# A change to a kernel

A Trainium2 kernel in raw Bass. Each change is traced through the code before it is run; then its result is given, and at the end why.

## The inputs

From the reference program:

~~~python
D_MODEL = 1024
BATCH = 1
SEQ = 256
DEPTH = 2
CHUNK = 64
N_HEADS = 16
HEAD_DIM = 64
IDX_HEADS = 8
IDX_DIM = 64
TOPK_MAX = 256
A_QBLOCK = 64
B_QBLOCK = 128
ROPE_THETA = 10000.0
D_FF = 2816
N_EXPERTS = 8
TOP_K = 2
RMS_EPS = 1e-6
kernel_name = "yoco_dsa_fox_moe_trunk"
_drawn_inputs = setup_inputs
def setup_inputs(seed: int = 0) -> dict:
    key = jax.random.key(seed)
    ks = jax.random.split(key, 20)
    n_a = DEPTH // 2
    n_b = DEPTH - n_a
    n_dense = (DEPTH + 1) // 2
    n_moe = DEPTH // 2
    hd = N_HEADS * HEAD_DIM
    a_in_width = 3 * hd + IDX_HEADS * IDX_DIM + IDX_DIM + IDX_HEADS
    out_scale = (2.0 * DEPTH) ** -0.5
    def w(k, shape, fan_in, extra=1.0):
        return jax.random.normal(k, shape, jnp.float32) * (fan_in ** -0.5) * extra
    def gain(k, shape):
        return 1.0 + 0.02 * jax.random.normal(k, shape, jnp.float32)
    return {
        "x": jax.random.normal(ks[0], (BATCH, SEQ, D_MODEL), jnp.float32),
        "a_norm": gain(ks[1], (n_a, D_MODEL)),
        "a_w_in": w(ks[2], (n_a, D_MODEL, a_in_width), D_MODEL),
        "a_w_out": w(ks[3], (n_a, hd, D_MODEL), hd, out_scale),
        "kv_norm": gain(ks[4], (D_MODEL,)),
        "w_kv": w(ks[5], (D_MODEL, 2 * hd + N_HEADS), D_MODEL),
        "b_f": 3.0 + 0.5 * jax.random.normal(ks[6], (N_HEADS,), jnp.float32),
        "b_norm": gain(ks[7], (n_b, D_MODEL)),
        "b_w_q": w(ks[8], (n_b, D_MODEL, hd), D_MODEL),
        "b_w_out": w(ks[9], (n_b, hd, D_MODEL), hd, out_scale),
        "ffn_norm": gain(ks[10], (DEPTH, D_MODEL)),
        "dense_w_gate_up": w(ks[11], (n_dense, D_MODEL, 2 * D_FF), D_MODEL),
        "dense_w_down": w(ks[12], (n_dense, D_FF, D_MODEL), D_FF, out_scale),
        "moe_router": w(ks[13], (n_moe, D_MODEL, N_EXPERTS), D_MODEL),
        "moe_w_gate_up": w(ks[14], (n_moe, N_EXPERTS, D_MODEL, 2 * D_FF), D_MODEL),
        "moe_w_down": w(ks[15], (n_moe, N_EXPERTS, D_FF, D_MODEL), D_FF, out_scale),
        "final_norm": gain(ks[16], (D_MODEL,)),
    }
def setup_inputs(seed=0):
    import zlib
    import numpy as np
    out = dict(_drawn_inputs(seed))
    spreads = {}
    factors = {'kv_norm': 3.601, 'b_norm': 8.0, 'final_norm': 2.862}
    for name, (base, spread) in spreads.items():
        noise = np.random.default_rng([zlib.crc32(name.encode()), seed]).standard_normal(out[name].shape)
        drawn = base * np.exp(spread * noise) if base else spread * noise
        out[name] = __import__('jax').numpy.asarray(drawn.astype(out[name].dtype))
    for name, factor in factors.items():
        out[name] = (out[name] * factor).astype(out[name].dtype)
    return out
~~~

## The kernel

This version passes the check below. Parts that the changes do not touch are left out, as marked.

~~~python
from contextlib import ExitStack
import numpy as np
import concourse.bass as bass
from concourse import mybir
F32 = mybir.dt.float32
F32R = mybir.dt.float32r
I32 = mybir.dt.int32
ALU = mybir.AluOpType
ACT = mybir.ActivationFunctionType
AX_X = mybir.AxisListType.X
P = 128
SEQ = 256
D = 1024
HEADS = 16
HD = 64
IDX_HEADS = 8
F = 2816
EXPERTS = 8
CHUNK = 64
TOPK = 64
EPS = 1e-6
T = SEQ // P
KC = D // P
FB = F // 256
HALF = 512
UNIT = 4 * HALF
A_TAIL = HD + IDX_HEADS
LOG = P + SEQ
BLOCKS = [
# ... lines 30 to 32 left out
    ("copy_q", 0), ("copy_q", 1),
    ("res", 0), ("res", 1),
    ("router", 0),
# ... lines 36 to 41 stand in the diff
    return before + (FFN_UNITS if b >= 10 else 0)
# ... lines 43 to 53 stand in the diff
    for b, (kind, _) in enumerate(BLOCKS):
        if kind in WIDTH and first_unit(b) == u:
            return KC * WIDTH[kind]
# ... lines 57 to 59 left out
def down_unit(b, blocks=FB):
# ... lines 61 to 68 left out
    def __init__(self, sem, n=0):
        self.sem, self.n = sem, n
    def by(self, instruction, k=1):
# ... lines 72 to 74 left out
def trunk(nc, x, pre_stream, moe_stream, gain_cols, final_norm, b_f, consts, out):
    with ExitStack() as ctx:
        def sb(name, shape, dt=F32):
            return ctx.enter_context(nc.sbuf_tensor(name, shape, dt))
        def sem(name):
            return ctx.enter_context(nc.semaphore(name))
# ... lines 81 to 88 left out
        xhat = sb("xhat", [P, T, D])
        scratch = sb("scratch", [P, 2304])
        cst = sb("cst", [P, 5 * P + LOG + 4 * HD])
        score = sb("score", [P, LOG])
        masks = sb("masks", [P, LOG])
        gains = sb("gains", [P, 5 * KC])
        bf_rows = sb("bf_rows", [P, HEADS])
        small = sb("small", [P, 480])
        flag = sb("flag", [P, 1], I32)
# ... lines 98 to 108 stand in the diff
        prob = scratch[:, 2 * LOG:4 * LOG].rearrange("p (b n) -> p b n", b=2)
        probT = scratch[:, 4 * LOG:6 * LOG].rearrange("p (b n) -> p b n", b=2)
        silu = scratch[:, 0:512].rearrange("p (b n) -> p b n", b=2)
        hid = scratch[:, 512:1024].rearrange("p (b n) -> p b n", b=2)
# ... lines 113 to 116 left out
        ident = cst[:, 0:P]
# ... lines 118 to 122 left out
        cos = cst[:, 5 * P + LOG:5 * P + LOG + 2 * HD].rearrange("p (t n) -> p t n", t=T)
        sin = cst[:, 5 * P + LOG + 2 * HD:5 * P + LOG + 4 * HD].rearrange("p (t n) -> p t n", t=T)
        neg_fT = sb("neg_fT", [P, SEQ])
# ... lines 126 to 130 left out
        ssq, ms, std, rstd = part(10), part(10), part(10), part(10)
        wi = part(16).rearrange("p (t n) -> p t n", t=T)
        top8 = part(16).rearrange("p (t n) -> p t n", t=T)
        row_max, neg_max, row_sum, row_inv, full_max = part(32), part(32), part(32), part(32), part(32)
        fz = part(32).rearrange("p (t n) -> p t n", t=T)
        fa, fe, fl, lf = part(32), part(32), part(32), part(32)
        f_tok = part(32).rearrange("p (t n) -> p t n", t=T)
        r_in = row_max[:, 0:28].rearrange("p (t n) -> p t n", t=T)
# ... lines 139 to 143 left out
        gate = fe[:, 0:16].rearrange("p (t n) -> p t n", t=T)
        slot = fl[:, 0:16].rearrange("p (t n) -> p t n", t=T)
# ... lines 146 to 152 stand in the diff
        spread_turned, spread_hi, spread_lo = sem("spread_turned"), sem("spread_hi"), sem("spread_lo")
        tile0_done, evict_dve, evict_act = sem("tile0_done"), sem("evict_dve"), sem("evict_act")
        rope_cos, rope_done, block_turned, turned_out = sem("rope_cos"), sem("rope_done"), sem("block_turned"), sem("turned_out")
        index_key_copy = sem("index_key_copy")
        index_done, relu_done, score_step = sem("index_done"), sem("relu_done"), sem("score_step")
        mask_made = sem("mask_made")
# ... lines 159 to 165 stand in the diff
        route_step, route_exp, route_cum = sem("route_step"), sem("route_exp"), sem("route_cum")
        pick_made, gathered, token_hi, token_lo = sem("pick_made"), sem("gathered"), sem("token_hi"), sem("token_lo")
        gate_picked, scattered = sem("gate_picked"), sem("scattered")
        shifted = sem("shifted")
        h_final, gain_landed, out_made, stored = sem("h_final"), sem("gain_landed"), sem("out_made"), sem("stored")
# ... lines 171 to 183 left out
        for kind, _ in BLOCKS:
            for t in range(T):
# ... lines 186 to 188 left out
                else:
                    n_dve += 1
                    block_evict.append((evict_dve, n_dve))
# ... lines 192 to 197 stand in the diff
            return T * ROPING.index(b) + t + 1
# ... lines 199 to 205 stand in the diff
            else:
# ... lines 207 to 209 left out
        def units_of(b):
            n = 1 if BLOCKS[b][0] in WIDTH else 2
            return range(first_unit(b), first_unit(b) + n)
# ... lines 213 to 218 stand in the diff
                s, _ = raw_slot(u)
                src = pre_stream[u, :, 0:words] if u < PRE else moe_stream[u - PRE, :, :]
                sp.dma_start(raw_at(s, words), src).then_inc(landed[s], 16)
# ... lines 222 to 232 stand in the diff
                load(u)
            for m in range(RING):
                if m < RING_PRE:
                    split_done(max(v for v in range(PRE) if v % RING_PRE == m) + 1)
                elif m == RING_PRE:
                    sp.wait_ge(pv_done, 2 * HEADS)
                load(PRE + m)
            def stream(first, last, back):
                with sp.Fori(first, last) as j:
                    for s in range(RING):
                        split_done(j * RING + (PRE - RING + s + 1))
                        sp.dma_start(raw_at(s, UNIT), moe_stream[j * RING + (s - back)]).then_inc(landed[s], 16)
# ... lines 245 to 255 left out
        def _(act):
            def hi(u):
                s, n = raw_slot(u)
                words = words_of(u)
                act.wait_ge(landed[s], 16 * n)
                if u >= SPLIT:
                    act.wait_ge(used, u - (SPLIT - 1))
                nc.scalar.activation(w_hi[:, u % SPLIT, 0:words], raw_at(s, words), ACT.Copy).then_inc(hi_made, 1)
            def norm(n):
                for t in range(T):
                    nc.scalar.activation(xhat[:, t, :], h[:, t, :], ACT.Square,
                                         accum_out=ssq[:, 2 * n + t:2 * n + t + 1]).then_inc(squares, 1)
# ... lines 268 to 280 stand in the diff
            def turn_out(b):
                kind, c = BLOCKS[b]
                for t in range(T):
# ... lines 284 to 310 stand in the diff
                        use(u)
                    if b - 1 in bs and b - 1 in TURNING:
                        turn_out(b - 1)
                    after_block(b)
                    if b == 3:
                        for i in range(IDX_HEADS):
                            act.wait_ge(index_done, i + 1)
                            if i >= 2:
                                act.wait_ge(score_step, 2 * (i - 1))
                            nc.scalar.activation(relu[:, i % 2, :], ps[:, 6 + i % 2, 0:LOG], ACT.Relu).then_inc(relu_done, 1)
# ... lines 321 to 327 stand in the diff
                        if n >= 2:
                            act.wait_ge(probs_turned, g - 1)
                        for t, cols in ((0, slice(0, P)), (1, slice(P, LOG))):
# ... lines 331 to 354 stand in the diff
                if b >= 1:
# ... lines 356 to 358 left out
                    nc.scalar.activation(hid_hi[:, (b - 1) % 2, :, :],
                                         ps[:, 6 + (b - 1) % 2, :].rearrange("p (c n) -> p c n", c=2),
                                         ACT.Copy).then_inc(hid_hi_made, 1)
                if b < FB:
                    use(DENSE_U + gate_up_unit(b, 1))
                    for t in range(T):
                        if t == 0:
                            act.wait_ge(gu_tile0, b + 1)
                        else:
# ... lines 368 to 392 stand in the diff
                nc.scalar.activation(r_exp[:, t, :], r_in[:, t, 0:EXPERTS], ACT.Exp, bias=r_neg[:, t:t + 1]).then_inc(route_exp, 1)
            def hi_moe(it, m):
# ... lines 395 to 398 left out
                nc.scalar.activation(w_hi[:, (PRE + m) % SPLIT, :], raw_at(s, UNIT), ACT.Copy).then_inc(hi_made, 1)
# ... lines 400 to 464 left out
        def _(dve):
            def lo(u):
                words = words_of(u)
                s, _ = raw_slot(u)
                n = dve_part(words)
                dve.wait_ge(hi_made, u + 1)
                nc.vector.tensor_tensor(w_lo[:, u % SPLIT, 0:n], raw_at(s, n), w_hi[:, u % SPLIT, 0:n].bitcast(F32),
                                        ALU.subtract).then_inc(lo_made_dve, 1)
            def norm(n):
                c = 2 * n
                dve.wait_ge(squares, 2 * (n + 1))
                nc.vector.tensor_scalar(ms[:, c:c + 2], ssq[:, c:c + 2], 1.0 / D, EPS, ALU.mult, ALU.add).then_inc(mean_made, 1)
# ... lines 477 to 490 stand in the diff
                        if g is None:
                            ins = nc.vector.tensor_tensor(x_lo[:, c, :], src, hi_part, ALU.subtract)
                        else:
                            ins = nc.vector.scalar_tensor_tensor(x_lo[:, c, :], src, gains[:, g * KC + c:g * KC + c + 1],
                                                                 hi_part, ALU.mult, ALU.subtract)
                        ins.then_inc(spread_lo, 1)
            f_steps = Count(f_step)
            def rope(b):
                kind, _ = BLOCKS[b]
                heads = 1 if kind == "tail_a" else 8
                for t in range(T):
                    block_ready(dve, b, t)
                    if t == 0 and b - 1 in TURNING:
                        dve.wait_ge(block_turned, turn_no(b - 1, T - 1))
# ... lines 505 to 538 stand in the diff
                if b in ROPING:
                    rope(b)
                elif kind == "res":
                    for t in range(T):
                        block_ready(dve, b, t)
                        cols = h[:, t, c * HALF:(c + 1) * HALF]
                        nc.vector.tensor_tensor(cols, ps[:, bank_of(b, t), :], cols, ALU.add).then_inc(evict_dve, 1)
                elif kind == "tail_f":
                    forget()
# ... lines 548 to 554 stand in the diff
                for i in range(IDX_HEADS):
# ... lines 556 to 575 left out
            rounds = [0]
            def blocks(bs):
                for b in bs:
                    for u in units_of(b):
                        lo(u + AHEAD)
                        if b in range(4, 8):
                            choose_keys()
                            rounds[0] += 1
                    after_block(b)
# ... lines 585 to 591 stand in the diff
                        if n >= 2:
                            dve.wait_ge(exp_done, 2 * (g - 1))
                        for t, cols in ((0, slice(0, P)), (1, slice(P, LOG))):
                            src, dst = ps[:, n % 2, cols], logit[:, n % 2, cols]
                            add = (masks if k == 0 else causal)[:, cols]
# ... lines 597 to 600 left out
                        if k == 0:
                            nc.vector.tensor_scalar(neg_max[:, two], row_max[:, two], -1.0, None, ALU.mult).then_inc(masked, 1)
                        else:
# ... lines 604 to 610 stand in the diff
                        dve.wait_ge(exp_done, 2 * (g + 1))
                        nc.vector.reciprocal(row_inv[:, two], row_sum[:, two]).then_inc(inv_made, 1)
                        dve.wait_ge(inv_made, g + 1)
                        dve.wait_ge(pv_done, g + 1)
# ... lines 615 to 637 stand in the diff
                if b >= 1:
# ... lines 639 to 642 left out
                if b < FB:
                    lo(DENSE_U + gate_up_unit(b, 1) + AHEAD)
                    for t in range(T):
# ... lines 646 to 670 stand in the diff
                dve.wait_ge(route_step, route.n)
            nc.vector.memset(r_in[:, :, EXPERTS:14], TAKEN).then_inc(route_step, 1)
# ... lines 673 to 675 left out
            dve.wait_ge(evict_dve, n_dve)
# ... lines 677 to 809 left out
        def _(pool):
# ... lines 811 to 814 left out
            def lo(u):
                pool.wait_ge(hi_made, u + 1)
                lo_part(u % SPLIT, raw_slot(u)[0], words_of(u))
            def rope(b):
                heads = 1 if BLOCKS[b][0] == "tail_a" else 8
                for t in range(T):
                    pool.wait_ge(evict_dve, evict_of(b, t)[1])
                    a, w = stage[:, t, 0:heads * HD], turned[:, t, 0:heads * HD]
                    if heads == 1:
# ... lines 824 to 829 stand in the diff
                if b == B_KV[0]:
# ... lines 831 to 836 left out
            def stream(first, last):
                with pool.Fori(first, last) as j:
                    for m in range(FFN_UNITS):
                        pool.wait_ge(hi_made, j * FFN_UNITS + (PRE + AHEAD + m + 1))
# ... lines 841 to 852 left out
        def _(pe):
            def mm3(dst, xh, xl, wh, wl, first, last):
                pe.matmul(dst, xh, wh, start=first, stop=False)
                pe.matmul(dst, xh, wl, start=False, stop=False)
                return pe.matmul(dst, xl, wh, start=False, stop=last)
            def split_of(u):
# ... lines 859 to 887 stand in the diff
                            cols = slice(k * width, (k + 1) * width)
                            toks = slice(t * P, (t + 1) * P)
                            mm = mm3(ps[:, bank_of(b, t), 0:width], x_hi[:, c, toks], x_lo[:, c, toks],
                                     wh[:, cols], wl[:, cols], c == 0, c == KC - 1)
                        if i == len(us) - 1 and t == 0:
                            mm.then_inc(tile0_done, 1)
                    mm.then_inc(used, 1)
            def turn(b):
                for t in range(T):
                    if b in ROPING:
                        pe.wait_ge(rope_done, rope_no(b, t))
                    else:
                        pe.wait_ge(*evict_of(b, t))
                    before = TURNING.index(b) - 1
                    if before >= 0:
                        pe.wait_ge(turned_out, T * before + t + 1)
                    n = 1 if BLOCKS[b][0] == "tail_a" else 4
# ... lines 905 to 916 stand in the diff
                        index()
                if bs[-1] in TURNING:
# ... lines 919 to 939 stand in the diff
                                               start=False, stop=True)
                        mm.then_inc(logits_done, 1)
                    if 1 <= n <= HEADS:
# ... lines 943 to 946 left out
                            pe.wait_ge(probT_made, g - 1)
# ... lines 948 to 954 stand in the diff
                        if m >= 2:
                            pe.wait_ge(head_out, 2 * (g - 1))
                        cols = slice(m * HD, (m + 1) * HD)
                        bank = 6 + m % 2
                        pe.matmul(ps[:, bank, 0:HD], probT[:, m % 2, 0:P], val[:, 0, cols], start=True, stop=True)
# ... lines 960 to 965 stand in the diff
                pe.matmul(ps[:, 6, 0:HEADS], upper, l0, start=True, stop=True)
                pe.matmul(ps[:, 6, HEADS:2 * HEADS], ones, l0, start=True, stop=False)
                pe.matmul(ps[:, 6, HEADS:2 * HEADS], upper, l1, start=False, stop=True)
# ... lines 969 to 988 stand in the diff
                            toks = slice(t * P, (t + 1) * P)
                            for k in range(4):
                                c = 4 * i + k
                                mm = mm3(ps[:, 4 + t, :], x_hi[:, c, toks], x_lo[:, c, toks],
                                         wh[:, k * HALF:(k + 1) * HALF], wl[:, k * HALF:(k + 1) * HALF], c == 0, c == KC - 1)
                            if i == 1 and t == 0:
                                mm.then_inc(gu_tile0, 1)
                        mm.then_inc(used, 1)
                    if b >= 1 and i == 0:
                        n = b - 1
                        pe.wait_ge(hid_done, T * (n + 1))
# ... lines 1000 to 1005 left out
                        mm.then_inc(hid_turned, 1)
                if b >= 1:
# ... lines 1008 to 1010 left out
                    for t in range(T):
                        toks = slice(t * P, (t + 1) * P)
                        for c in range(2):
                            for k in range(2):
                                cols = slice(k * D + c * HALF, k * D + (c + 1) * HALF)
                                mm = mm3(ps[:, 2 * t + c, :], hid_hi[:, n % 2, k, toks], hid_lo[:, n % 2, k, toks],
# ... lines 1017 to 1040 stand in the diff
                i = (PRE + m) % SPLIT
                return w_hi[:, i, :], w_lo[:, i, :]
            def gather(it, e):
                pe.wait_ge(pick_made, it * 4 + 2 * (e + 1))
                if e >= 1:
                    pe.wait_ge(added, it * 8 + 4 * e)
                for c in range(KC):
                    for t in range(T):
                        mm = pe.matmul(ps[:, 6 + c // 4, (c % 4) * P:(c % 4 + 1) * P], xhat[:, t, c * P:(c + 1) * P],
                                       pick[:, t, :], start=(t == 0), stop=(t == T - 1))
                mm.then_inc(gathered, 1)
# ... lines 1052 to 1140 left out
    chunks = np.where(col // CHUNK <= row // CHUNK, 0.0, NEG)
# ... lines 1142 to 1146 left out
    cos, sin = np.cos(ang), np.sin(ang)
# ... lines 1148 to 1203 left out
~~~

## The check

Each version is built for the chip and then run in the instruction-level simulator with its race detector on. The run must end, and the outputs must be finite and agree with the reference within bounds. A version can fail by a data race, a semaphore race, a deadlock, NaN or inf, wrong values, a read of memory that it has not written, or a refusal by the build. The simulator fills memory that was never written with NaN and refuses most reads of bytes that still belong to an earlier tile.

## Change 1, to the kernel above

~~~diff
--- before.py
+++ after.py
@@ -36,6 +36,7 @@
 ]
 WIDTH = {"tail_a": A_TAIL, "tail_f": HEADS, "router": EXPERTS}
 B_A, B_OUT_A, B_KV, B_Q, B_OUT_B, B_ROUTER = range(0, 8), range(8, 10), range(10, 15), range(15, 17), range(17, 19), 19
+SPREAD_A, SPREAD_B = 1, 5
 FFN_UNITS = 3 * FB
 def first_unit(b):
     before = sum(1 if BLOCKS[i][0] in WIDTH else 2 for i in range(b))
@@ -43,11 +44,12 @@
 DENSE_U = first_unit(9) + 2
 PRE = first_unit(B_ROUTER) + 1
 MOE_UNITS = EXPERTS * FFN_UNITS
-RING_PRE = 7
+RING_PRE = 6
 RING = 11
 SPLIT = 3
 AHEAD = 3
 ROUTE_EXP, ROUTE_CHOSEN, ROUTE_STEPS = 5, 9, 17
+ZEROED = 5
 NEG = -1e30
 TAKEN = -3e38
 def unit_words(u):
@@ -98,11 +100,12 @@
         ps = ctx.enter_context(nc.psum_tensor("ps", [P, 8, HALF], F32))
         region = raw[:, RING_PRE * UNIT:RING * UNIT]
         qT = region[:, 0:2048].rearrange("p (c t) -> p c t", c=KC)
-        kT = region[:, 2048:4096].rearrange("p (c t) -> p c t", c=KC)
-        val = region[:, 4096:6144].rearrange("p (t d) -> p t d", t=T)
-        qiT = region[:, 6144:7168].rearrange("p (c t) -> p c t", c=IDX_HEADS // 2)
-        kiT = region[:, 7168:7424]
-        relu = region[:, 7424:7424 + 2 * LOG].rearrange("p (b n) -> p b n", b=2)
+        kT = region[:, 2048:6144].rearrange("p (o c t) -> p o c t", o=2, c=KC)
+        val = region[:, 6144:8192].rearrange("p (t d) -> p t d", t=T)
+        qiT = region[:, 8192:9216].rearrange("p (c t) -> p c t", c=IDX_HEADS // 2)
+        relu = region[:, 9216:9216 + 2 * LOG].rearrange("p (b n) -> p b n", b=2)
+        kiT_low = region[:, 9984:10240]
+        kiT_high = scratch[:, 2048:2304]
         stage = scratch[:, 0:1024].rearrange("p (t n) -> p t n", t=T)
         turned = scratch[:, 1024:2048].rearrange("p (t n) -> p t n", t=T)
         logit = scratch[:, 0:2 * LOG].rearrange("p (b n) -> p b n", b=2)
@@ -146,7 +149,9 @@
         r_den, r_inv, r_neg = lf[:, 0:2], lf[:, 2:4], lf[:, 4:6]
         r_most = lf[:, 6:7]
         fin_gain = raw[:, 0:D]
-        x_landed, consts_landed, small_landed = sem("x_landed"), sem("consts_landed"), sem("small_landed")
+        x_landed, ident_landed, consts_landed, small_landed = (sem(n) for n in (
+            "x_landed", "ident_landed", "consts_landed", "small_landed"))
+        zeroed = sem("zeroed")
         landed = [sem(f"landed{s}") for s in range(RING)]
         hi_made, lo_made_dve, lo_made_pool, used = sem("hi_made"), sem("lo_made_dve"), sem("lo_made_pool"), sem("used")
         squares, mean_made, std_made, rstd_made, xhat_made = (sem(n) for n in ("squares", "mean_made", "std_made", "rstd_made", "xhat_made"))
@@ -159,7 +164,7 @@
         logits_done, masked, exp_done, probs_turned, probT_made = (sem(n) for n in ("logits_done", "masked", "exp_done", "probs_turned", "probT_made"))
         pv_done, inv_made, head_out = sem("pv_done"), sem("inv_made"), sem("head_out")
         max_step = sem("max_step")
-        f_step, f_exp, f_ln, f_cum, f_out, padded = (sem(n) for n in ("f_step", "f_exp", "f_ln", "f_cum", "f_out", "padded"))
+        f_step, f_exp, f_ln, f_cum, f_out = (sem(n) for n in ("f_step", "f_exp", "f_ln", "f_cum", "f_out"))
         gu_tile0, silu_done, hid_done, hid_turned, hid_hi_made, hid_lo_made = (sem(n) for n in (
             "gu_tile0", "silu_done", "hid_done", "hid_turned", "hid_hi_made", "hid_lo_made"))
         added = sem("added")
@@ -192,6 +197,14 @@
         TURNING = [b for b, (kind, _) in enumerate(BLOCKS) if kind.startswith(("rope", "copy", "tail_a"))]
         ROPING = [b for b, (kind, _) in enumerate(BLOCKS) if kind.startswith(("rope", "tail_a"))]
         TURNED = T * len(TURNING)
+        def norm_of(b):
+            return None if BLOCKS[b][0] == "res" else 0 if b in B_A else 2 if b < B_ROUTER else 3
+        def rstd_of(b, t):
+            return rstd[:, 2 * norm_of(b) + t:2 * norm_of(b) + t + 1]
+        def spread_bank(s, j):
+            return 2 + j % 2 if s in (SPREAD_A, SPREAD_B) else 4 + j
+        def spread_round(n):
+            return (n - 6) // 4 if n >= 6 and n % 4 == 2 else None
         def turn_no(b, t):
             return T * TURNING.index(b) + t + 1
         def rope_no(b, t):
@@ -199,7 +212,7 @@
         def evict_of(b, t):
             return block_evict[T * b + t]
         def bank_of(b, t):
-            return (b % 2) * 2 + t
+            return ((b + (b >= B_OUT_B[0])) % 2) * 2 + t
         def block_ready(eng, b, t):
             if t == 0:
                 eng.wait_ge(tile0_done, b + 1)
@@ -213,6 +226,7 @@
         block = ctx.enter_context(nc.Block())
         @block.sync
         def _(sp):
+            sp.dma_start(ident, consts[:, 0:P]).then_inc(ident_landed, 16)
             sp.dma_start(h[:, :, :], x[0].rearrange("(t p) d -> p t d", p=P)).then_inc(x_landed, 16)
             def load(u):
                 words = words_of(u)
@@ -222,11 +236,11 @@
             def split_done(n):
                 sp.wait_ge(lo_made_dve, n)
                 sp.wait_ge(lo_made_pool, n)
+            sp.dma_start(gains[:, :], gain_cols).then_inc(small_landed, 16)
+            sp.dma_start(bf_rows[:, :], b_f.partition_broadcast(P)).then_inc(small_landed, 16)
             for u in range(RING_PRE):
-                if u == 1:
-                    sp.dma_start(cst[:, :], consts).then_inc(consts_landed, 16)
-                    sp.dma_start(gains[:, :], gain_cols).then_inc(small_landed, 16)
-                    sp.dma_start(bf_rows[:, :], b_f.partition_broadcast(P)).then_inc(small_landed, 16)
+                if u == 2:
+                    sp.dma_start(cst[:, P:], consts[:, P:]).then_inc(consts_landed, 16)
                 load(u)
             for u in range(RING_PRE, PRE):
                 split_done(u - RING_PRE + 1)
@@ -268,13 +282,13 @@
                 act.wait_ge(mean_made, n + 1)
                 c = 2 * n
                 nc.scalar.activation(std[:, c:c + 2], ms[:, c:c + 2], ACT.Sqrt).then_inc(std_made, 1)
-            def spread(s):
-                for j in range(KC // 2):
+            def spread(s, rounds=range(KC // 2)):
+                for j in rounds:
                     act.wait_ge(spread_turned, 4 * s + j + 1)
                     if s == 0 and j == 0:
                         act.wait_ge(small_landed, 32)
                     for c in (2 * j, 2 * j + 1):
-                        src = ps[:, 4 + j % 2, (c % 2) * SEQ:(c % 2 + 1) * SEQ]
+                        src = ps[:, spread_bank(s, j), (c % 2) * SEQ:(c % 2 + 1) * SEQ]
                         g = SPREAD[s]
                         scale = 1.0 if g is None else gains[:, g * KC + c:g * KC + c + 1]
                         nc.scalar.activation(x_hi[:, c, :], src, ACT.Copy, scale=scale).then_inc(spread_hi, 1)
@@ -284,27 +298,35 @@
                     act.wait_ge(block_turned, turn_no(b, t))
                     src = ps[:, 4 + t, :].rearrange("p (c n) -> p c n", c=4)
                     tok = slice(t * P, (t + 1) * P)
+                    low, high = slice(0, HD), slice(HD, P)
                     if kind == "tail_a":
-                        nc.scalar.activation(kiT[:, tok], ps[:, 4 + t, 0:P], ACT.Copy).then_inc(turned_out, 1)
+                        nc.scalar.activation(kiT_low[low, tok], ps[low, 4 + t, 0:P], ACT.Copy)
+                        nc.scalar.activation(kiT_high[high, tok], ps[high, 4 + t, 0:P], ACT.Copy).then_inc(turned_out, 1)
+                    elif kind.endswith("k"):
+                        nc.scalar.activation(kT[low, 0, 4 * c:4 * c + 4, tok], src[low], ACT.Copy)
+                        nc.scalar.activation(kT[high, 1, 4 * c:4 * c + 4, tok], src[high], ACT.Copy).then_inc(turned_out, 1)
                     else:
-                        dst = {"rope_index": qiT}.get(kind, kT if kind.endswith("k") else qT)
+                        dst = qiT if kind == "rope_index" else qT
                         scale = HD ** -0.5 if kind.endswith("q") else 1.0
                         nc.scalar.activation(dst[:, 4 * c:4 * c + 4, tok], src, ACT.Copy, scale=scale).then_inc(turned_out, 1)
             def use(u):
                 hi(u + AHEAD)
             def after_block(b):
                 kind, c = BLOCKS[b]
+                if kind in ("v", "copy_k", "copy_q"):
+                    act.wait_ge(rstd_made, norm_of(b) + 1)
                 if kind == "v":
                     for t in range(T):
                         block_ready(act, b, t)
-                        nc.scalar.activation(val[:, t, c * HALF:(c + 1) * HALF], ps[:, bank_of(b, t), :],
-                                             ACT.Copy).then_inc(evict_act, 1)
+                        nc.scalar.activation(val[:, t, c * HALF:(c + 1) * HALF], ps[:, bank_of(b, t), :], ACT.Copy,
+                                             scale=rstd_of(b, t)).then_inc(evict_act, 1)
                 if kind in ("copy_k", "copy_q"):
                     for t in range(T):
                         block_ready(act, b, t)
                         if t == 0 and b - 1 in TURNING:
                             act.wait_ge(block_turned, turn_no(b - 1, T - 1))
-                        nc.scalar.activation(stage[:, t, :], ps[:, bank_of(b, t), :], ACT.Copy).then_inc(evict_act, 1)
+                        nc.scalar.activation(stage[:, t, :], ps[:, bank_of(b, t), :], ACT.Copy,
+                                             scale=rstd_of(b, t)).then_inc(evict_act, 1)
             def blocks(bs):
                 for b in bs:
                     for u in units_of(b):
@@ -321,7 +343,7 @@
                 if bs[-1] in TURNING:
                     turn_out(bs[-1])
             def attention(k):
-                for n in range(HEADS + 1):
+                for n in range(HEADS + 3):
                     if n < HEADS:
                         g = k * HEADS + n
                         act.wait_ge(masked, g + 1)
@@ -331,24 +353,27 @@
                             nc.scalar.activation(prob[:, n % 2, cols], logit[:, n % 2, cols], ACT.Exp,
                                                  bias=neg_max[:, 2 * n + t:2 * n + t + 1],
                                                  accum_out=row_sum[:, 2 * n + t:2 * n + t + 1]).then_inc(exp_done, 1)
-                    if n >= 1:
+                    if 1 <= n <= HEADS:
                         g = k * HEADS + n - 1
                         act.wait_ge(probs_turned, g + 1)
                         if n - 1 >= 2:
                             act.wait_ge(pv_done, g - 1)
                         nc.scalar.activation(probT[:, (n - 1) % 2, :], ps[:, 4 + (n - 1) % 2, 0:LOG], ACT.Copy).then_inc(probT_made, 1)
+                    if spread_round(n) is not None:
+                        spread((SPREAD_A, SPREAD_B)[k], [spread_round(n)])
+            spread(0)
+            for u in range(AHEAD - 1):
+                hi(u)
             act.wait_ge(x_landed, 16)
             norm(0)
-            for u in range(AHEAD):
-                hi(u)
-            spread(0)
+            hi(AHEAD - 1)
             blocks(B_A)
             attention(0)
-            spread(1)
             blocks(B_OUT_A)
+            spread(2)
             act.wait_ge(evict_dve, evict_of(B_OUT_A[-1], T - 1)[1])
             norm(1)
-            spread(2)
+            act.wait_ge(rstd_made, 2)
             for b in range(FB + 1):
                 if b < FB:
                     use(DENSE_U + gate_up_unit(b, 0))
@@ -368,25 +393,25 @@
                             act.wait_ge(used, DENSE_U + gate_up_unit(b, 1) + 1)
                         if b >= 1:
                             act.wait_ge(hid_done, T * (b - 1) + t + 1)
-                        nc.scalar.activation(silu[:, t, :], ps[:, 4 + t, 0:256], ACT.Silu).then_inc(silu_done, 1)
+                        nc.scalar.activation(silu[:, t, :], ps[:, 4 + t, 0:256], ACT.Silu,
+                                             scale=rstd[:, 2 + t:3 + t]).then_inc(silu_done, 1)
                 if b >= 1:
                     use(DENSE_U + down_unit(b - 1))
+            spread(3)
             act.wait_ge(added, 4)
             norm(2)
-            spread(3)
             blocks(B_KV)
+            spread(4)
             act.wait_ge(f_step, 2)
             nc.scalar.activation(fe[:, :], fa[:, :], ACT.Exp, scale=-1.0).then_inc(f_exp, 1)
             act.wait_ge(f_exp, 1)
             nc.scalar.activation(fl[:, :], fe[:, :], ACT.Ln, bias=1.0).then_inc(f_ln, 1)
-            spread(4)
             blocks(B_Q)
             attention(1)
-            spread(5)
             blocks(B_OUT_B)
+            spread(6)
             act.wait_ge(evict_dve, evict_of(B_OUT_B[-1], T - 1)[1])
             norm(3)
-            spread(6)
             blocks([B_ROUTER])
             act.wait_ge(route_step, ROUTE_EXP)
             for t in range(T):
@@ -477,14 +502,14 @@
                 dve.wait_ge(std_made, n + 1)
                 nc.vector.reciprocal(rstd[:, c:c + 2], std[:, c:c + 2]).then_inc(rstd_made, 1)
                 dve.wait_ge(rstd_made, n + 1)
-                if n < 4:
+                if n == 3:
                     for t in range(T):
                         nc.vector.tensor_scalar(xhat[:, t, :], h[:, t, :], rstd[:, c + t:c + t + 1], None,
                                                 ALU.mult).then_inc(xhat_made, 1)
-            def spread(s):
-                for j in range(KC // 2):
+            def spread(s, rounds=range(KC // 2)):
+                for j in rounds:
                     for c in (2 * j, 2 * j + 1):
-                        src = ps[:, 4 + j % 2, (c % 2) * SEQ:(c % 2 + 1) * SEQ]
+                        src = ps[:, spread_bank(s, j), (c % 2) * SEQ:(c % 2 + 1) * SEQ]
                         g = SPREAD[s]
                         dve.wait_ge(spread_hi, KC * s + 2 * (j + 1))
                         hi_part = x_hi[:, c, :].bitcast(F32)
@@ -505,34 +530,36 @@
                     src = ps[:, bank_of(b, t), 0:heads * HD].rearrange("p (h j d) -> p h j d", j=2, d=HD // 2)
                     w = turned[:, t, 0:heads * HD].rearrange("p (h j d) -> p h j d", j=2, d=HD // 2)
                     if kind == "tail_a":
-                        nc.vector.tensor_scalar(wi[:, t, :], ps[:, bank_of(b, t), HD:A_TAIL], IDX_HEADS ** -0.5, None,
-                                                ALU.mult).then_inc(rope_cos, 1)
-                    c = cos[:, t, :].rearrange("p (j d) -> p j d", j=2)
+                        nc.vector.tensor_scalar(wi[:, t, :], ps[:, bank_of(b, t), HD:A_TAIL], rstd_of(b, t),
+                                                IDX_HEADS ** -0.5, ALU.mult, ALU.mult).then_inc(rope_cos, 1)
                     s = sin[:, t, :].rearrange("p (j d) -> p j d", j=2)
-                    nc.vector.tensor_tensor(
+                    nc.vector.scalar_tensor_tensor(
                         stage[:, t, 0:heads * HD].rearrange("p (h n) -> p h n", n=HD),
-                        ps[:, bank_of(b, t), 0:heads * HD].rearrange("p (h n) -> p h n", n=HD),
-                        cos[:, t, :].unsqueeze(1).to_broadcast([P, heads, HD]), ALU.mult).then_inc(rope_cos, 1)
+                        ps[:, bank_of(b, t), 0:heads * HD].rearrange("p (h n) -> p h n", n=HD), rstd_of(b, t),
+                        cos[:, t, :].unsqueeze(1).to_broadcast([P, heads, HD]), ALU.mult, ALU.mult).then_inc(rope_cos, 1)
                     for j in range(2):
-                        ins = nc.vector.tensor_tensor(w[:, :, j, :], src[:, :, 1 - j, :],
-                                                      s[:, j:j + 1, :].to_broadcast([P, heads, HD // 2]), ALU.mult)
+                        ins = nc.vector.scalar_tensor_tensor(w[:, :, j, :], src[:, :, 1 - j, :], rstd_of(b, t),
+                                                             s[:, j:j + 1, :].to_broadcast([P, heads, HD // 2]),
+                                                             ALU.mult, ALU.mult)
                         ins.then_inc(rope_cos if j == 0 else evict_dve, 1)
             def forget():
                 b = B_KV[-1]
                 for t in range(T):
                     block_ready(dve, b, t)
-                    nc.vector.tensor_tensor(fz[:, t, :], ps[:, bank_of(b, t), 0:HEADS], bf_rows[:, :], ALU.add).then_inc(evict_dve, 1)
+                    nc.vector.scalar_tensor_tensor(fz[:, t, :], ps[:, bank_of(b, t), 0:HEADS], rstd_of(b, t), bf_rows[:, :],
+                                                   ALU.mult, ALU.add).then_inc(evict_dve, 1)
                 dve.wait_ge(evict_dve, evict_of(b, T - 1)[1])
                 zf = fz.rearrange("p t n -> p (t n)")
                 f_steps.by(nc.vector.scalar_tensor_tensor(fa[:, :], zf, -1.0, zf, ALU.mult, ALU.max))
                 f_steps.by(nc.vector.tensor_scalar(f_tok.rearrange("p t n -> p (t n)"), zf, 0.0, None, ALU.min))
+            def forget_sum():
                 dve.wait_ge(f_ln, 1)
                 dve.wait_ge(f_step, 2)
                 f_steps.by(nc.vector.tensor_tensor(lf[:, :], f_tok.rearrange("p t n -> p (t n)"), fl[:, :], ALU.subtract))
+            def forget_out():
                 dve.wait_ge(f_cum, 1)
                 nc.vector.tensor_copy(f_tok.rearrange("p t n -> p (t n)"), ps[:, 6, 0:2 * HEADS]).then_inc(f_out, 1)
-                nc.vector.memset(neg_fT[:, :], 0.0).then_inc(padded, 1)
-                dve.wait_ge(padded, 1)
+                dve.wait_ge(zeroed, ZEROED)
                 nc.vector.tensor_scalar(neg_fT[0:HEADS, :], ps[0:HEADS, 7, 0:SEQ], -1.0, None, ALU.mult).then_inc(f_out, 1)
             def after_block(b):
                 kind, c = BLOCKS[b]
@@ -548,7 +575,8 @@
                 elif kind == "router":
                     for t in range(T):
                         block_ready(dve, b, t)
-                        nc.vector.tensor_copy(r_in[:, t, 0:EXPERTS], ps[:, bank_of(b, t), 0:EXPERTS]).then_inc(evict_dve, 1)
+                        nc.vector.tensor_scalar(r_in[:, t, 0:EXPERTS], ps[:, bank_of(b, t), 0:EXPERTS], rstd_of(b, t), None,
+                                                ALU.mult).then_inc(evict_dve, 1)
             scores = Count(score_step)
             spans = ((slice(0, P), slice(0, P)), (slice(P, LOG), slice(2 * P, LOG)))
             def add_scores():
@@ -585,7 +613,7 @@
                     if b == 3:
                         add_scores()
             def attention(k):
-                for n in range(HEADS + 2):
+                for n in range(HEADS + 3):
                     if n < HEADS:
                         g = k * HEADS + n
                         dve.wait_ge(logits_done, g + 1)
@@ -604,7 +632,7 @@
                             steps.by(nc.vector.tensor_tensor(full_max[:, two], row_max[:, two], f_tok[:, :, n], ALU.add))
                             dve.wait_ge(max_step, steps.n)
                             nc.vector.tensor_tensor(neg_max[:, two], f_tok[:, :, n], full_max[:, two], ALU.subtract).then_inc(masked, 1)
-                    if n >= 2:
+                    if 2 <= n < HEADS + 2:
                         m = n - 2
                         g = k * HEADS + m
                         two = slice(2 * m, 2 * m + 2)
@@ -615,23 +643,24 @@
                         for t in range(T):
                             nc.vector.tensor_scalar(xhat[:, t, m * HD:(m + 1) * HD], ps[:, 6 + m % 2, t * HD:(t + 1) * HD],
                                                     row_inv[:, 2 * m + t:2 * m + t + 1], None, ALU.mult).then_inc(head_out, 1)
+                    if spread_round(n) is not None:
+                        spread((SPREAD_A, SPREAD_B)[k], [spread_round(n)])
             steps = Count(max_step)
-            dve.wait_ge(x_landed, 16)
-            norm(0)
-            for u in range(AHEAD):
-                lo(u)
             dve.wait_ge(small_landed, 32)
             spread(0)
+            for u in range(AHEAD - 1):
+                lo(u)
+            norm(0)
+            lo(AHEAD - 1)
             dve.wait_ge(consts_landed, 16)
             blocks(B_A)
             assert rounds[0] * 8 == TOPK
             nc.vector.tensor_scalar(masks[:, :], score[:, :], TAKEN / 2, NEG, ALU.is_gt, ALU.mult).then_inc(mask_made, 1)
             dve.wait_ge(mask_made, 1)
             attention(0)
-            spread(1)
             blocks(B_OUT_A)
+            spread(2)
             norm(1)
-            spread(2)
             for b in range(FB + 1):
                 if b < FB:
                     lo(DENSE_U + gate_up_unit(b, 0) + AHEAD)
@@ -646,25 +675,27 @@
                         dve.wait_ge(silu_done, T * b + t + 1)
                         if b >= 1 and t == 0:
                             dve.wait_ge(hid_turned, b)
-                        nc.vector.tensor_tensor(hid[:, t, :], ps[:, 4 + t, 256:512], silu[:, t, :], ALU.mult).then_inc(hid_done, 1)
+                        nc.vector.scalar_tensor_tensor(hid[:, t, :], ps[:, 4 + t, 256:512], rstd[:, 2 + t:3 + t], silu[:, t, :],
+                                                       ALU.mult, ALU.mult).then_inc(hid_done, 1)
                 if b >= 1:
                     lo(DENSE_U + down_unit(b - 1) + AHEAD)
             dve.wait_ge(used, DENSE_U + FFN_UNITS)
-            for t in range(T):
-                for c in range(2):
+            for c in range(2):
+                for t in range(T):
                     cols = h[:, t, c * HALF:(c + 1) * HALF]
                     nc.vector.tensor_tensor(cols, ps[:, 2 * t + c, :], cols, ALU.add).then_inc(added, 1)
+            spread(3)
             norm(2)
-            spread(3)
             blocks(B_KV)
             spread(4)
+            forget_sum()
             blocks(B_Q)
+            forget_out()
             dve.wait_ge(f_out, 2)
             attention(1)
-            spread(5)
             blocks(B_OUT_B)
+            spread(6)
             norm(3)
-            spread(6)
             route = Count(route_step)
             def link(ins):
                 route.by(ins)
@@ -824,6 +855,12 @@
                         nc.gpsimd.tensor_tensor(stage[:, t, HD:2 * HD], a, w, ALU.add).then_inc(index_key_copy, 1)
                         pool.wait_ge(index_key_copy, t + 1)
                     nc.gpsimd.tensor_tensor(a, a, w, ALU.add).then_inc(rope_done, 1)
+            zeros = (kT[HD:P, 0, :, :], kT[0:HD, 1, :, :], kiT_low[HD:P, :], kiT_high[0:HD, :], neg_fT[:, :])
+            for i, block_of_zeros in enumerate(zeros):
+                if i:
+                    pool.wait_ge(zeroed, i)
+                nc.gpsimd.memset(block_of_zeros, 0.0).then_inc(zeroed, 1)
+            assert len(zeros) == ZEROED
             for u in range(AHEAD):
                 lo(u)
             for b in range(len(BLOCKS)):
@@ -859,29 +896,35 @@
                 pe.wait_ge(lo_made_dve, u + 1)
                 pe.wait_ge(lo_made_pool, u + 1)
                 return w_hi[:, u % SPLIT, :], w_lo[:, u % SPLIT, :]
-            def spread(s):
-                if s in (1, 5):
-                    pe.wait_ge(head_out, 2 * HEADS * (1 if s == 1 else 2))
-                else:
-                    pe.wait_ge(xhat_made, T * {0: 1, 2: 2, 3: 3, 4: 3, 6: 4}[s])
+            def spread(s, rounds=range(KC // 2)):
+                src = xhat if s in (SPREAD_A, SPREAD_B) else h
                 if s == 4:
                     pe.wait_ge(turned_out, turn_no(B_KV[1], T - 1))
-                for j in range(KC // 2):
-                    if j >= 2:
-                        pe.wait_ge(spread_lo, KC * s + 2 * (j - 1))
+                for j in rounds:
+                    if s == 0 and j == 0:
+                        pe.wait_ge(x_landed, 16)
+                    elif s in (SPREAD_A, SPREAD_B):
+                        pe.wait_ge(head_out, 2 * (HEADS * (s == SPREAD_B) + 4 * (j + 1)))
+                        if j >= 2:
+                            pe.wait_ge(spread_lo, KC * s + 2 * (j - 1))
+                    elif s in (2, 6):
+                        pe.wait_ge(*evict_of((B_OUT_A if s == 2 else B_OUT_B)[j // 2], T - 1))
+                    elif s == 3:
+                        pe.wait_ge(added, T * (j // 2 + 1))
                     for c in (2 * j, 2 * j + 1):
                         for t in range(T):
                             at_col = (c % 2) * SEQ + t * P
-                            mm = pe.transpose(ps[:, 4 + j % 2, at_col:at_col + P], xhat[:, t, c * P:(c + 1) * P], ident)
+                            mm = pe.transpose(ps[:, spread_bank(s, j), at_col:at_col + P], src[:, t, c * P:(c + 1) * P], ident)
                     mm.then_inc(spread_turned, 1)
-                pe.wait_ge(spread_lo, KC * (s + 1))
-            def project(b):
+            def project(b, s=None):
                 kind, _ = BLOCKS[b]
                 width = WIDTH.get(kind, HALF)
                 us = units_of(b)
                 chunks = KC // len(us)
                 for i, u in enumerate(us):
                     wh, wl = split_of(u)
+                    if s is not None:
+                        pe.wait_ge(spread_lo, KC * s + (i + 1) * chunks)
                     for t in range(T):
                         for k in range(chunks):
                             c = i * chunks + k
@@ -905,12 +948,12 @@
                     for i in range(n):
                         mm = pe.transpose(ps[:, 4 + t, i * P:(i + 1) * P], stage[:, t, i * P:(i + 1) * P], ident)
                     mm.then_inc(block_turned, 1)
-            def blocks(bs):
+            def blocks(bs, s):
                 for b in bs:
-                    if b - 2 in bs:
+                    if b - 2 in bs or b in B_Q:
                         for t in range(T):
                             pe.wait_ge(*evict_of(b - 2, t))
-                    project(b)
+                    project(b, s if b == bs[0] else None)
                     if b - 1 in bs and b - 1 in TURNING:
                         turn(b - 1)
                     if b == 3:
@@ -919,21 +962,22 @@
                     turn(bs[-1])
             def index():
                 pe.wait_ge(turned_out, turn_no(1, T - 1))
+                pe.wait_ge(zeroed, ZEROED)
                 for i in range(IDX_HEADS):
                     if i >= 2:
                         pe.wait_ge(relu_done, i - 1)
-                    rows, c, bank = slice((i % 2) * HD, (i % 2 + 1) * HD), i // 2, 6 + i % 2
-                    pe.matmul(ps[:, bank, 0:P], qiT[rows, c, 0:P], kiT[rows, 0:P], start=True, stop=True)
-                    pe.matmul(ps[:, bank, P:LOG], qiT[rows, c, P:SEQ], kiT[rows, :], start=True, stop=True).then_inc(index_done, 1)
+                    c, bank, key = i // 2, 6 + i % 2, (kiT_low, kiT_high)[i % 2]
+                    pe.matmul(ps[:, bank, 0:P], qiT[:, c, 0:P], key[:, 0:P], start=True, stop=True)
+                    pe.matmul(ps[:, bank, P:LOG], qiT[:, c, P:SEQ], key, start=True, stop=True).then_inc(index_done, 1)
             def attention(k):
-                for n in range(HEADS + 2):
+                for n in range(HEADS + 3):
                     if n < HEADS:
                         g = k * HEADS + n
                         if n >= 2:
                             pe.wait_ge(masked, g - 1)
-                        rows, c = slice((n % 2) * HD, (n % 2 + 1) * HD), n // 2
+                        c = n // 2
                         for t, cols, keys in ((0, slice(0, P), P), (1, slice(P, LOG), SEQ)):
-                            mm = pe.matmul(ps[:, n % 2, cols], qT[rows, c, t * P:(t + 1) * P], kT[rows, c, 0:keys],
+                            mm = pe.matmul(ps[:, n % 2, cols], qT[:, c, t * P:(t + 1) * P], kT[:, n % 2, c, 0:keys],
                                            start=True, stop=(k == 0))
                             if k == 1:
                                 mm = pe.matmul(ps[:, n % 2, cols], ident[:, n:n + 1].to_broadcast([P, P]), neg_fT[:, 0:keys],
@@ -948,7 +992,7 @@
                         for i in range(3):
                             mm = pe.transpose(ps[:, 4 + m % 2, i * P:(i + 1) * P], prob[:, m % 2, i * P:(i + 1) * P], ident)
                         mm.then_inc(probs_turned, 1)
-                    if n >= 2:
+                    if 2 <= n < HEADS + 2:
                         m = n - 2
                         g = k * HEADS + m
                         pe.wait_ge(probT_made, g + 1)
@@ -960,6 +1004,8 @@
                         pe.matmul(ps[:, bank, HD:2 * HD], probT[:, m % 2, P:2 * P], val[:, 0, cols], start=True, stop=False)
                         pe.matmul(ps[:, bank, HD:2 * HD], probT[:, m % 2, 2 * P:LOG], val[:, 1, cols],
                                   start=False, stop=True).then_inc(pv_done, 1)
+                    if spread_round(n) is not None:
+                        spread((SPREAD_A, SPREAD_B)[k], [spread_round(n)])
             def forget():
                 pe.wait_ge(f_step, 3)
                 l0, l1 = lf[:, 0:HEADS], lf[:, HEADS:2 * HEADS]
@@ -969,20 +1015,21 @@
                 pe.matmul(ps[0:HEADS, 7, 0:P], l0, upper, start=True, stop=True)
                 pe.matmul(ps[0:HEADS, 7, P:SEQ], l0, ones, start=True, stop=False)
                 pe.matmul(ps[0:HEADS, 7, P:SEQ], l1, upper, start=False, stop=True).then_inc(f_cum, 1)
-            pe.wait_ge(consts_landed, 16)
+            pe.wait_ge(ident_landed, 16)
             spread(0)
-            blocks(B_A)
+            blocks(B_A, 0)
             pe.wait_ge(mask_made, 1)
             pe.wait_ge(*evict_of(7, T - 1))
             pe.wait_ge(turned_out, turn_no(5, T - 1))
             attention(0)
-            spread(1)
-            blocks(B_OUT_A)
+            blocks(B_OUT_A, SPREAD_A)
             spread(2)
             for b in range(FB + 1):
                 for i in range(2):
                     if b < FB:
                         wh, wl = split_of(DENSE_U + gate_up_unit(b, i))
+                        if b == 0:
+                            pe.wait_ge(spread_lo, KC * 2 + 4 * (i + 1))
                         for t in range(T):
                             if b >= 1 and i == 0:
                                 pe.wait_ge(hid_done, T * (b - 1) + t + 1)
@@ -1017,24 +1064,25 @@
                                          wh[:, cols], wl[:, cols], n == 0 and k == 0, n == FB - 1 and k == 1)
                     mm.then_inc(used, 1)
             spread(3)
-            blocks(B_KV)
+            blocks(B_KV, 3)
+            spread(4)
+            blocks(B_Q, 4)
+            pe.wait_ge(consts_landed, 16)
             forget()
-            spread(4)
-            blocks(B_Q)
             pe.wait_ge(turned_out, turn_no(B_Q[-1], T - 1))
             pe.wait_ge(*evict_of(B_KV[3], T - 1))
             pe.wait_ge(f_out, 2)
             attention(1)
-            spread(5)
-            blocks(B_OUT_B)
+            blocks(B_OUT_B, SPREAD_B)
             spread(6)
-            blocks([B_ROUTER])
+            blocks([B_ROUTER], 6)
             pe.wait_ge(route_step, ROUTE_CHOSEN)
             pe.matmul(ps[:, 6, 0:8], upper, chosen[:, 0, :], start=True, stop=True)
             pe.matmul(ps[:, 6, 8:16], ones, chosen[:, 0, :], start=True, stop=False)
             pe.matmul(ps[:, 6, 8:16], upper, chosen[:, 1, :], start=False, stop=True)
             pe.matmul(ps[:, 6, 16:24], ones, chosen[:, 0, :], start=True, stop=False)
             pe.matmul(ps[:, 6, 16:24], ones, chosen[:, 1, :], start=False, stop=True).then_inc(route_cum, 1)
+            pe.wait_ge(xhat_made, T)
             def split_of_moe(it, m):
                 pe.wait_ge(lo_made_dve, it * (2 * FFN_UNITS) + (PRE + m + 1))
                 pe.wait_ge(lo_made_pool, it * (2 * FFN_UNITS) + (PRE + m + 1))
~~~

### Trace

1. The hunks in order.
   - Constants: SPREAD_A/B = 1/5, RING_PRE 7→6, ZEROED = 5.
   - Views: `kT` gains an `o` axis; `kiT` splits into `kiT_low` (region) and `kiT_high` (scratch 2048:2304).
   - Semaphores: `ident_landed` and `zeroed` in, `padded` out.
   - Helpers: `norm_of`, `rstd_of`, `spread_bank`, `spread_round`; `bank_of` shifts from block 17.
   - sync: ident, gains and the rest of `cst` load separately.
   - ACT, DVE and PE: spreads read raw `h`, `rstd` moves to evictions, spreads 1 and 5 move inside attention, and the forget steps move.
   - Pool: five memsets. PE: full 128-row contractions and new waits.

2. Space in `region`: 5·2048 = 10240 words. `qT` ends at 2048, `kT` at 6144, `val` at 8192, `qiT` at 9216, `relu` at 9984, `kiT_low` at 10240. It fits exactly. Pre-units use `raw` slots 0..5, and slots 6..10 load only after `sp.wait_ge(pv_done, 2 * HEADS)`; by then every logit and PV matmul has completed, since the Trainium skill's TensorE page says matmuls complete in program order.

3. The ring count. Blocks 0..18 give 17·2 + 2 = 36, plus 33, so PRE = 70. With six slots, slots 0..3 get 12 loads and slots 4 and 5 get 11. The sync refill computes `max(v ... v % RING_PRE == m)`, which handles that; slot 3 waits for 70 splits. The landed counts in `raw_slot` and `hi_moe` are in omitted lines, so whether they handle uneven slots is open. Nothing printed contradicts them.

4. Does `kiT_high` collide with `probT` (scratch 1536:2304)? `index()` reads it at block 3. ACT writes `probT` only after `probs_turned`, issued by PE after those matmuls. The Pool zero of rows 0:64 is ordered by `pe.wait_ge(zeroed, ZEROED)`. Stage and turned end at 2048. Closed.

5. Who writes all rows of the widened keys? `kT[64:128, 0]` and `kT[0:64, 1]` come from Pool; the other halves from `turn_out`, for kinds ending in "k". `kiT_low` and `kiT_high` split likewise. Tail rows 64:128 of the transposed PSUM hold the duplicate key from `stage[:, t, HD:2 * HD]`. The first ACT write of each pair has no increment; ACT is strict FIFO per the skill, and the second write's increment follows it. The existing rope similarly lets Pool read `stage` on `evict_dve` alone. The zeros survive to attention(1), as nothing reloads the region before then. The product over 128 rows adds zero times finite `qT`, so values are kept.

6. Start-up. PE waits `ident_landed`, then `x_landed` at s=0, j=0. ACT runs spread(0), hi 0 and 1, norm(0), hi 2; DVE runs spread(0), lo 0 and 1, norm(0), lo 2. `hi_made` reaches 2 before DVE needs 2, and norm exchanges squares, mean, std and rstd with neither side stuck. DVE lost `x_landed`, but its first touch of `h` follows `tile0_done` from PE, which waited. `upper` and `ones` are first read in `forget()`, after `consts_landed`.

7. Plain spreads use banks 4..7 once each, with no reuse wait.
   - s=0: turn(0) writes banks 4 and 5 after project(0) waited spread_lo 8; index uses 6 and 7 later.
   - s=2: banks 4..7 were freed by head_out 32. The dense i=0 wait is 16+4 = 20, covering banks 4 and 5; i=1 waits 24 before bank 6 is turned.
   - s=3: added 4 and the final down matmul's inputs precede it.
   - s=4: banks 4 and 5 by `turned_out` of block 11; `forget()` reuses 6 and 7 after block 15 waited 40.
   - s=6: attention's reads ended at head_out 64.

8. Spreads inside attention: rounds at n = 6, 10, 14, 18 give j = 0..3, and `range(HEADS + 3)` reaches 18. At n=6, PE waits head_out 8, heads 0..3, which DVE finishes at n=5. DVE's n=6 needs pv_done 5, issued by PE before its spread. ACT's n=6 needs probs_turned 6, also earlier on PE. At n=18, head_out 32 is due from DVE's n=17. For k=1 the target is 2·(16+16) = 64. Banks 2 and 3 are unused by attention; j=2 waits spread_lo 8s+2 and j=3 waits 8s+4. No cycle remains.

9. Bank shift: block 17 takes 0,1; 18 takes 2,3; 19 takes 0,1. Blocks 8 and 17 write banks freed by the final masks; 9 and 18 follow the full spread_lo wait. Block 15 takes 2,3 and waits for 13; block 16 takes 0,1 and waits for 14. Router waits through spread(6) for 17 and 18 to be added. Block 10 follows added 4 from spread(3).

10. Is the delayed normalisation right? rstd is per token, so it commutes with the projection. `norm_of` gives 0 for A, 2 for KV and Q, 3 for router; columns 2n+t match `norm`. ACT waits `rstd_made` before v and copies; DVE ran norm first. The dense gate uses Silu(rstd·x) and up is scaled separately, both with columns 2+t. `tail_f` multiplies before adding the bias. Attention outputs (s=1,5) stay unscaled with "res".

11. `x_hi` overwritten early? Each ACT write in `spread` follows `spread_turned`, issued after PE's previous readers. Partial `h` reads: s=2, j=0,1 need columns 0:512, exactly block 8's eviction; s=3 needs added 2, and DVE now adds c=0 for both tiles first. `xhat` written by norm(3) is final before MoE: `pe.wait_ge(xhat_made, T)`, with only n=3 incrementing.

12. Forget chain: DVE steps 1 and 2 in block 14, spread(4), then `forget_sum` waits f_ln. ACT produces it after spread(4). PE's `forget` follows B_Q and waits f_step 3; DVE's `forget_out` waits f_cum after B_Q. `neg_fT` zeros are ordered by zeroed 5. No cycle.

13. Operands: each new `scalar_tensor_tensor` has one PSUM tensor, one SBUF tensor and a [P,1] scalar. Pool memsets touch SBUF only. Legal on the printed lines.

14. Weighing: no fault followed from any step. The riskiest new access is the raw-`h` transpose with interleaved `x_hi` rewrites; ahead of `project`, the rewrites are closed by `pe.wait_ge(spread_lo, KC * s + (i + 1) * chunks)` and the `spread_turned` order. The remaining doubt is the omitted landed count for the uneven ring. The forecast is a pass.

Verdict before the run: it passes the check (chance of passing: 80 in 100).

### Result

The version passed the check.

## Why change 1 passed

A near version failed with a data race:

~~~text
PsumBankConflict: PSUM bank conflict (core 0): Activation READ(ps) and the earlier PE WRITE(ps) both use PSUM bank 3, partitions 0-31, and nothing orders them: the earlier instruction is PE instruction #2150 and engine Activation is only synchronized with PE instructions through #2132.
Prior Instruction I-9345 :  PE Matmult out=[dt.float32@ps_set+1536:[[4096, 128], [1, 512]]] in=[dt.float32r@w_hi_set+4608:[[6144, 128], [1, 512]], dt.float32r@x_lo_set+384:[[2048, 128], [1, 128]]] start_tensor_calc=False stop_tensor_calc=False tile_size=(128, 128) tile_position=(0, 0) 
[cut]
~~~

From that version to this one:

~~~diff
--- before.py
+++ after.py
@@ -213,5 +213,5 @@
             return block_evict[T * b + t]
         def bank_of(b, t):
-            return (b % 2) * 2 + t
+            return ((b + (b >= B_OUT_B[0])) % 2) * 2 + t
         def block_ready(eng, b, t):
             if t == 0:
~~~

The tightest place is the hand-over from the spread inside attention(1) to `project(17)`. Rounds j=2 and 3 use banks 2 and 3 (`2 + j % 2`). The first unit of block 17 waits only for `spread_lo` 8·5+4 = 44, which covers rounds 0 and 1. Round 2 is closed by another wait: before round 3 PE waited for `head_out` 64, which DVE reaches at n=17, after its own round 2 at n=14. Round 3, in bank 3, is not closed, so ACT and DVE may still be reading it when the matmuls start.

In this version `((b + (b >= B_OUT_B[0])) % 2) * 2 + t` gives block 17 banks 0 and 1. The logits there were read before DVE could reach `head_out` 64, for which PE waited. Block 18 takes banks 2 and 3 after the second unit's wait for 48.

The near version's `(b % 2) * 2 + t` put block 17 on banks 2 and 3. The PE write in its message fits: `ps_set+1536` is bank 3, `w_hi_set+4608` is split slot 2 (unit 65, 65 % 3 = 2) at k=1, and `x_lo_set+384` is c=1, t=1. That is the 18th matmul of the unit, and 2132+18 = 2150. The ACT read is cut off, but very likely it is round 3's `x_hi` copy. Block 8 is even, so attention(0) never met this.

The PSUM page states the deciding rule: two engines must be kept apart per bank and quadrant.

On a chip. No chip run of this version is shown, and a pass in the simulator leaves that open.

The trace in hindsight. Steps 8 and 9 decided it: banks 2 and 3 belong to the spread, block 17 takes 0 and 1, and "9 and 18 follow the full spread_lo wait". That closes the real risk, though step 14 ranked the raw-`h` transpose and the `x_hi` rewrite above it.

Step 7 is false in "added 4 and the final down matmul's inputs precede it": round j=0 of spread(3) waits `added` T·(0//2+1) = 2, as step 11 says, and the wait for 4 comes first at j=2. Banks 4 to 7 were still free by then, because every add follows the last down matmul.

Step 3 rested on the left-out `raw_slot` and `hi_moe`; the pass settles that doubt in the simulator. Step 5's first ACT write without an increment is accepted there too.

To carry over. When a spread or copy through PSUM is moved next to a projection that starts after only part of it, list the banks whose rounds the first partial wait does not cover, and check that the projection's bank parity avoids them for each block that follows, here 8 and 17.
